# A change to a kernel

A Trainium2 kernel in raw Bass. Each change is traced through the code before it is run; then its result is given, and at the end why.

## The inputs

From the reference program:

~~~python
D_MODEL = 1024
BATCH = 1
SEQ = 256
DEPTH = 1
MEM_LEN = 256
EPS = 1e-5
NEG = -1e30
RET_HEADS = 4
RET_DK = 64
RET_DV = 128
RET_CHUNK = 128
MOBA_HEADS = 8
MOBA_HD = 64
MOBA_BLOCK = 256
MOBA_TOPK = 3
MOBA_QCHUNK = 32
MEM_HEADS = 4
MEM_HD = 128
N_BRANCH = 3
N_EXPERTS = 32
TOP_K = 4
D_FF = D_MODEL
SWIGLU_LIMIT = 7.0
SWIGLU_ALPHA = 1.702
MOE_BLOCK = 256
RET_Q = RET_HEADS * RET_DK
RET_V = RET_HEADS * RET_DV
MOBA_W = MOBA_HEADS * MOBA_HD
MEM_W = MEM_HEADS * MEM_HD
IN_SPLITS = (RET_Q, RET_Q, RET_V, RET_V, MOBA_W, MOBA_W, MOBA_W, MEM_W, N_BRANCH * D_MODEL)
D_IN = sum(IN_SPLITS)
SPLIT_POINTS = tuple(int(v) for v in np.cumsum(IN_SPLITS)[:-1])
kernel_name = "hybrid_retention_moba_memory_moe"
_drawn_inputs = setup_inputs
def setup_inputs(seed: int = 0) -> dict:
    key = jax.random.key(seed)
    ks = jax.random.split(key, 24)
    f32 = jnp.float32
    def nrm(k, shape, fan_in):
        return jax.random.normal(k, shape, f32) * (fan_in ** -0.5)
    def gain(k, shape):
        return 1.0 + 0.02 * jax.random.normal(k, shape, f32)
    L = DEPTH
    return {
        "x": jax.random.normal(ks[0], (BATCH, SEQ, D_MODEL), f32),
        "mem": jax.random.normal(ks[1], (BATCH, MEM_LEN, D_MODEL), f32),
        "g_mix": gain(ks[2], (L, D_MODEL)),
        "w_in": nrm(ks[3], (L, D_MODEL, D_IN), D_MODEL),
        "b_gate": 0.01 * jax.random.normal(ks[4], (L, N_BRANCH * D_MODEL), f32),
        "g_ret_out": gain(ks[5], (L, RET_DV)),
        "g_moba_q": gain(ks[6], (L, MOBA_HD)),
        "g_moba_k": gain(ks[7], (L, MOBA_HD)),
        "g_mem": gain(ks[8], (L, D_MODEL)),
        "w_mem_kv": nrm(ks[9], (L, D_MODEL, 2 * MEM_W), D_MODEL),
        "g_mem_q": gain(ks[10], (L, MEM_HD)),
        "g_mem_k": gain(ks[11], (L, MEM_HD)),
        "w_br_ret": nrm(ks[12], (L, RET_V, D_MODEL), RET_V),
        "w_br_moba": nrm(ks[13], (L, MOBA_W, D_MODEL), MOBA_W),
        "w_br_mem": nrm(ks[14], (L, MEM_W, D_MODEL), MEM_W),
        "w_out": nrm(ks[15], (L, D_MODEL, D_MODEL), D_MODEL),
        "g_ffn": gain(ks[16], (L, D_MODEL)),
        "w_router": nrm(ks[17], (L, D_MODEL, N_EXPERTS), D_MODEL),
        "b_router": 0.01 * jax.random.normal(ks[18], (L, N_EXPERTS), f32),
        "w_mlp1": nrm(ks[19], (L, N_EXPERTS, D_MODEL, 2 * D_FF), D_MODEL),
        "b_mlp1": 0.01 * jax.random.normal(ks[20], (L, N_EXPERTS, 2 * D_FF), f32),
        "w_mlp2": nrm(ks[21], (L, N_EXPERTS, D_FF, D_MODEL), D_FF),
        "b_mlp2": 0.01 * jax.random.normal(ks[22], (L, N_EXPERTS, D_MODEL), f32),
    }
def setup_inputs(seed=0):
    import zlib
    import numpy as np
    out = dict(_drawn_inputs(seed))
    spreads = {}
    factors = {'b_gate': 3.87,
     'g_moba_q': 11.473,
     'g_moba_k': 2.851,
     'g_mem': 4.56,
     'g_mem_q': 2.995,
     'g_mem_k': 2.812,
     'b_mlp1': 21.599,
     'b_mlp2': 24.789,
     'g_ret_out': 5.028,
     'b_router': 3.814,
     'g_ffn': 2.829}
    for name, (base, spread) in spreads.items():
        noise = np.random.default_rng([zlib.crc32(name.encode()), seed]).standard_normal(out[name].shape)
        drawn = base * np.exp(spread * noise) if base else spread * noise
        out[name] = __import__('jax').numpy.asarray(drawn.astype(out[name].dtype))
    for name, factor in factors.items():
        out[name] = (out[name] * factor).astype(out[name].dtype)
    return out
~~~

## The kernel

This version passes the check below. Parts that the changes do not touch are left out, as marked.

~~~python
import concourse.bass as bass
from concourse import mybir
# ... lines 3 to 8 stand in the diff
ACT = mybir.ActivationFunctionType
AX = mybir.AxisListType
P = 128
S = 256
TT = S // P
D = 1024
KC = D // P
# ... lines 16 to 19 left out
NE = 32
# ... lines 21 to 23 left out
SL = 64
# ... lines 25 to 54 left out
LOADS = [("up", 0, u) for u in range(W1U)]
for _j in range(1, LOOPED + 1):
    LOADS += [("up", _j, u) for u in range(W1U)] + [("down", _j - 1, v) for v in range(W2U)]
SLOTS_N = 10
SINGLE_ITEMS = 4
APART = [LOADS[3], LOADS[11]]
FIRST = [load for load in LOADS[:SLOTS_N + len(APART)] if load not in APART]
# ... lines 62 to 69 stand in the diff
SLOT = {load: HOMES[n] for n, load in enumerate(FIRST)}
SLOT.update({load: HOMES[n % SLOTS_N] for n, load in enumerate(LOADS[LATER:])})
FIRST_IN = {SLOT[load]: load for load in FIRST}
def held_before(n):
    return FIRST[n - LATER] if n - LATER < SLOTS_N else LOADS[n - SLOTS_N]
# ... lines 75 to 79 left out
    loaded[SLOT[_load]] += not (in_pairs(_load) and _load[2] % 2)
    LANDED[_load] = loaded[LANDED_AT[_load]]
LAST_DOWN = [HOMES[(len(LOADS) + v - LATER) % SLOTS_N] for v in range(W2U)]
# ... lines 83 to 89 stand in the diff
HEADS = [("moba", h) for h in range(MOBA_H)] + [("mem", h) for h in range(MEM_H)]
NH = len(HEADS)
SLOTS = ["mv", "rg"] + [f"gate{i}" for i in range(6)]
# ... lines 93 to 95 left out
def schedule():
# ... lines 97 to 146 left out
    steps += [("half", "out1")] + tasks(*[("xT", t, 1) for t in tiles]) + [("route",)]
    assert not rest and sorted(s[1] for s in steps if s[0] == "split") == SPLIT_UNITS
    return steps
LATE = [("cnt",), ("off",), ("tabT",), ("tab",)]
# ... lines 151 to 163 stand in the diff
STEPS = schedule()
TASKS = {s[1:]: n for n, s in enumerate([s for s in STEPS if s[0] == "task"])}
N_TASKS = len(TASKS)
# ... lines 167 to 195 left out
def build(nc, a, out):
    ctx = ExitStack()
    with ctx:
        def sem(name):
            return ctx.enter_context(nc.semaphore(name))
        def sb(name, shape, dt=F32, scope=ctx):
            return scope.enter_context(nc.sbuf_tensor(name, shape, dt))
# ... lines 203 to 268 left out
        XG = sb("XG", [P, KC, SL])
        R = sb("R", [P, 512])
        first = ExitStack()
        AT = sb("AT", [P, KC, SL], scope=first)
        Y = sb("Y", [P, 512], scope=first)
        first.close()
# ... lines 275 to 280 stand in the diff
        MG = sb("MG", [P, TT, NE])
        lg = sb("lg", [P, TT, NE])
        row_tile = sb("row_tile", [P, FF2])
        b2s = row_tile[0:NE, 0:D]
# ... lines 285 to 289 left out
        X = sb("X", [P, TT, D])
# ... lines 291 to 295 left out
        ident, before, ones, slotn = (misc[:, i * P:(i + 1) * P] for i in range(4))
# ... lines 297 to 307 left out
        rowgain = gains[:, 3 * KC + 5:].rearrange("p (h c o) -> p h c o", h=2, o=1)
# ... lines 309 to 312 left out
        spare = sb("spare", [1, 4])
        v8 = sb("v8", [P, TT, 8])
# ... lines 315 to 321 stand in the diff
        parts_lg = ohw[:, :, :, :].rearrange("p t k e -> p (t k e)")
        SS = parts_lg.rearrange("p (t s) -> p t s", t=TT)
        rt = sb("rt", [NE, 96])
        selw = sb("selw", [NE, 2, MAX_ITEMS])
        tabT = sb("tabT", [NE, 2, S])
        PG = sb("PG", [P, 2, TT, MAX_ITEMS])
        posi, gi = PG[:, 0, :, :], PG[:, 1, :, :]
        posm, G = posi[:, :, 0:NE], gi[:, :, 0:NE]
# ... lines 330 to 347 left out
        banks = [PS[:, i * 512:(i + 1) * 512] for i in range(8)]
# ... lines 349 to 353 left out
        half_used, half_in = sem("half_used"), [sem(f"half_in{i}") for i in range(len(HALVES))]
        first_half = {load: sem(f"first_half{i}") for i, load in enumerate(TWO_ROWS)}
        apart_in = {(load, c): sem(f"apart_in{i}{c}") for i, load in enumerate(APART) for c in range(2)}
        first_rows, first_xt, first_xg = sem("first_rows"), sem("first_xt"), sem("first_xg")
        first_ga, pos0_done, pos_done = sem("first_ga"), sem("pos0_done"), sem("pos_done")
# ... lines 359 to 389 left out
        rout = sem("rout")
        rexp = sem("rexp")
        b1h, b1l, b1_cut = sem("b1h"), sem("b1l"), sem("b1_cut")
        zeroed = sem("zeroed")
        up_used, down_used = sem("up_used"), sem("down_used")
        sg_done = sem("sg_done")
        ss_mat = sem("ss_mat")
        st_pe, st_act = sem("st_pe"), sem("st_act")
        ga_pe, rows_act, xt_pe, xg = sem("ga_pe"), sem("rows_act"), sem("xt_pe"), sem("xg")
        swi = sem("swi")
        sgm = sem("sgm")
        tr_pe, at = sem("tr_pe"), sem("at")
# ... lines 402 to 417 left out
        def late_in_sbuf(eng, key):
            n = LATE.index(key)
            eng.wait_ge(late_read[n % 2], n // 2 + 1)
# ... lines 421 to 452 left out
        def _(sp):
            w1, w2 = a["w_mlp1"][0], a["w_mlp2"][0]
            def load_w1_half(e, u, tile, landed):
                rows = w1[e, 512 * (u // 2):512 * (u // 2) + 512, :].rearrange("e (p k) n -> p (e k) n", k=4)
                sp.dma_start(tile.rearrange("p (k n) -> p k n", k=2), rows[:, 2 * (u % 2):2 * (u % 2) + 2, :]).then_inc(landed, 16)
            def load_w1_row(load, c, tile, landed):
                _, j, u = load
                rows = w1[j, 512 * (u // 2):512 * (u // 2) + 512, :].rearrange("(p k) n -> p k n", k=4)
# ... lines 461 to 465 left out
            def load_w2_rows(e, v, tile, k0, n, landed):
                rows = w2[e, 4 * v * P:(4 * v + 4) * P, :].rearrange("e (p k) n -> p (e k) n", k=4)
                sp.dma_start(tile[:, k0 * D:(k0 + n) * D].rearrange("p (k n) -> p k n", k=n), rows[:, k0:k0 + n, :]).then_inc(landed, 16)
            def load_apart(load, c, h):
                _, j, u = load
                rows = w1[j, 512 * (u // 2):512 * (u // 2) + 512, :].rearrange("(p k) n -> p k n", k=4)
# ... lines 472 to 484 left out
            for m, (g, hk) in enumerate(UNITS):
# ... lines 486 to 521 left out
                if m == UNITS_DONE[GI["cv"]] + 2:
                    sp.wait_ge(task_done, TASKS[("qT", "ck", 1)] + 1)
                    for part in range(2):
                        for half in range(2):
                            rows = b1raw[64 * part + 32 * half:64 * part + 32 * half + 32, :]
# ... lines 527 to 609 left out
                    tile, landed, _ = weight_tile("up", j, u)
# ... lines 611 to 614 left out
                    tile, landed, _ = weight_tile("down", j - 1, v)
# ... lines 616 to 621 left out
            for v in range(W2U):
                kind, j, u = LOADS[len(LOADS) + v - SLOTS_N]
                sp.wait_ge(*((up_used, W1U * j + u + 1) if kind == "up" else (down_used, W2U * j + u + 1)))
# ... lines 625 to 631 left out
            for t in range(TT):
                sp.wait_ge(end_dve, t + 1)
                sp.dma_start(out[0, t * P:(t + 1) * P, 512:D], acc[:, t, 512:D]).then_inc(out_dma, 16)
            sp.wait_ge(out_dma, 16 * 4)
        @block.gpsimd
        def _(pool):
            def normalised(h):
# ... lines 639 to 642 left out
                for it in range(TT):
                    cols = SCORE_COLS[it] if HEADS[h][0] == "moba" else slice(it * S, (it + 1) * S)
                    ins = pool.tensor_scalar(probs[h % 4][:, cols], probs[h % 4][:, cols], smx[:, 3, 2 * h + it:2 * h + it + 1], None, ALU.mult)
                ins.then_inc(norm_done, 1)
# ... lines 647 to 652 stand in the diff
        @block.scalar
        def _(act):
            def roots(name, count, n):
# ... lines 656 to 680 left out
            def mix_high(m):
# ... lines 682 to 687 left out
                act.activation(mix_high_part(m)[:, :], raw[m % MIX_RING][:, :], ACT.Copy).then_inc(wh_done, 1)
# ... lines 689 to 691 left out
            act.activation(hTh[:, :, :], hTf, ACT.Copy).then_inc(hTh_done, 1)
            for step in STEPS:
                if step[0] == "split":
                    if step[1] != EARLY_SPLIT:
                        mix_high(step[1])
                    if step[1] == SPLIT_UNITS[1]:
                        for t in range(TT):
# ... lines 699 to 701 left out
                            act.activation(sq, X[:, t, :], ACT.Square, accum_out=stat[:, 0, t:t + 1]).then_inc(sq_done, 1)
# ... lines 703 to 726 left out
                elif step[0] == "group":
# ... lines 728 to 744 left out
                    elif g in V:
                        if g == "cv":
                            act.wait_ge(b1_in, 64)
                            act.activation(b1_high, b1raw[64:P, :], ACT.Copy).then_inc(b1_cut, 1)
# ... lines 749 to 762 left out
                else:
# ... lines 764 to 771 left out
                    elif kind == "pT":
# ... lines 773 to 777 left out
                        act.activation(PT[h % 4][:, 0:n], b[:, 0:n], ACT.Copy).then_inc(read_sem(key), 1)
                    elif kind == "pv":
                        br, c = key[1:]
                        act.wait_ge(task_done, TASKS[key] + 1)
                        act.activation(oTp[br][0][:, c, :], b[:, 0:S], ACT.Copy).then_inc(part_high, 1)
# ... lines 783 to 787 left out
                    elif kind == "yT":
                        n, t = key[1:]
                        act.wait_ge(task_done, TASKS[key] + 1)
                        act.activation(hTh[:, 4 * n:4 * n + 4, t * P:(t + 1) * P], b.rearrange("p (c s) -> p c s", s=P),
                                       ACT.Copy).then_inc(part_high, 1)
# ... lines 793 to 804 left out
                if step == ("group", "br_moba0"):
# ... lines 806 to 808 left out
                    act.activation(b1s[:, :], b1raw[:, :], ACT.Copy).then_inc(b1h, 1)
                if step == ("group", "br_mem1"):
                    load_table(ACT.Sqrt, 1)
                for n, t in {("half", "out0"): [(0, 0), (0, 1)], ("half", "out1"): [(1, 0)], ("task", "xT", 0, 1): [(1, 1)]}.get(step, []):
                    act.wait_ge(x2_done, TT * n + t + 1)
                    act.wait_ge(sq_done, sum(SQUARES[:-1]) + TT * n + t)
                    act.activation(squares[:, :], X[:, t, 512 * n:512 * n + 512], ACT.Square,
                                   accum_out=stat[:, 1, 8 + TT * n + t:9 + TT * n + t]).then_inc(sq_done, 1)
            def gathered_rows(i):
# ... lines 818 to 827 stand in the diff
                    act.activation(e4[:, t, :], v8[:, t, 0:4], ACT.Exp, bias=nv[:, t:t + 1],
                                   accum_out=se[:, t:t + 1]).then_inc(rexp, 1)
                load_table(ACT.Sigmoid, 3)
            def output_rows(i):
                act.wait_ge(down_used, W2U * (i + 1))
                act.activation(Y[:, :], banks[2], ACT.Copy).then_inc(yc, 1)
            def scatter_matrix(i):
                act.wait_ge(st_pe, i + 1)
                act.activation(ST[:, :], banks[6][:, 0:S], ACT.Copy).then_inc(st_act, 1)
            def activations(j):
                act.wait_ge(tr_pe, j + 1)
                act.activation(AT[:, :, :].rearrange("p (h c) s -> p h c s", h=2),
                               banks[5].rearrange("p (c h s) -> p h c s", h=2, s=SL), ACT.Copy).then_inc(at, 1)
# ... lines 841 to 860 left out
            act.activation(STL[0:SL, :], banks[6][0:SL, :], ACT.Copy).then_inc(st_act, 1)
            for n in range(2):
                act.activation(STL[SL:P, n * S:(n + 1) * S], banks[6][SL:P, (1 - n) * S:(2 - n) * S], ACT.Copy).then_inc(st_act, 1)
            act.wait_ge(tr_pe, j + 1)
            act.activation(AT2.rearrange("p (h c) s -> p h c s", h=2),
                           banks[1].rearrange("p (c h s) -> p h c s", h=2, s=SL), ACT.Copy).then_inc(at, 1)
            act.wait_ge(down_used, W2U * j)
            act.activation(Y[0:SL, :], banks[2][0:SL, :], ACT.Copy).then_inc(yc, 1)
            act.activation(Y2[SL:P, :], banks[2][SL:P, :], ACT.Copy).then_inc(yc, 1)
            act.wait_ge(down_used, W2U * (j + 1))
            act.activation(Y[SL:P, :], banks[0][SL:P, :], ACT.Copy).then_inc(yc, 1)
            for t in range(TT):
                act.wait_ge(sc_pe, 4 * (j - 1) + 2 * t + 1)
                act.activation(acc[:, t, 0:512], banks[LAST_BANK[t, 0]], ACT.Copy).then_inc(end_act, 1)
# ... lines 875 to 878 left out
        def _(dve):
            def linked(ins, s, value):
                ins.then_inc(s, 1)
                dve.wait_ge(s, value)
# ... lines 883 to 887 left out
            def row_roots(name):
# ... lines 889 to 891 left out
                dve.scalar_tensor_tensor(eps2[:, e:e + TT], sd, EPS, sd, ALU.mult, ALU.mult).then_inc(eps2_done, 1)
            def with_gain(src, k0, k1, c):
                dve.tensor_tensor(hTf[:, k0:k1, :], src[:, k0:k1, :],
                                  gcol[:, c + k0:c + k1].rearrange("p (c o) -> p c o", o=1).to_broadcast([P, k1 - k0, S]),
                                  ALU.mult).then_inc(hTf_done, 1)
# ... lines 897 to 916 left out
            for step in STEPS:
# ... lines 918 to 943 left out
                if step[0] in ("group", "half", "evac"):
# ... lines 945 to 981 left out
                    elif g.startswith("gate"):
# ... lines 983 to 985 left out
                        for t in range(TT):
                            ins = dve.scalar_tensor_tensor(gate_homes[i][:, t, :], P2[:, t, :], rx[:, t:t + 1], gate_bias[:, 512 * i:512 * i + 512],
# ... lines 988 to 990 left out
                    elif g.startswith("br_"):
                        n, br = int(g[-1]), g[3:-1]
                        gate = 2 * {"ret": 0, "moba": 1, "mem": 2}[br] + n
                        half = slice(512 * n, 512 * n + 512)
# ... lines 995 to 1006 left out
                    elif g.startswith("out"):
                        n = int(g[-1])
                        half = slice(512 * n, 512 * n + 512)
                        rows = {("half", "out0"): [0, 1], ("half", "out1"): [0, 1]}.get(step, [])
# ... lines 1011 to 1028 left out
                elif kind == "ret_s":
# ... lines 1030 to 1036 left out
                    dve.tensor_tensor(retS[h % 2], b[:, 0:384], decay[:, 384 * h:384 * h + 384], ALU.mult).then_inc(done, 1)
                elif kind == "ret_o":
# ... lines 1039 to 1041 left out
                    dve.tensor_reduce(stat[:, 0, 16 * i:16 * i + 4], sq[:, 0:512].rearrange("p (g d) -> p g d", d=RET_DV),
                                      AX.X, ALU.add).then_inc(ss_done, 1)
                    r = reciprocal_roots(f"ret{hp}", 4)
                    dve.tensor_tensor(o_ret[:, :, 256 * hp:256 * hp + 256].rearrange("p t (h d) -> p t h d", d=RET_DV),
                                      b.rearrange("p (t h d) -> p t h d", t=TT, d=RET_DV),
                                      r.rearrange("p (t h o) -> p t h o", t=TT, o=1).to_broadcast([P, TT, 2, RET_DV]),
                                      ALU.mult).then_inc(done, 1)
                elif kind == "sc":
# ... lines 1050 to 1065 left out
                    else:
                        linked(dve.tensor_reduce(smx[:, 0, cols], b.rearrange("p (t s) -> p t s", s=S), AX.X, ALU.max),
                               max_done, 2 * h + 1)
                        dve.tensor_scalar(smx[:, 1, cols], smx[:, 0, cols], -1.0, None, ALU.mult).then_inc(max_done, 1)
# ... lines 1070 to 1087 left out
                elif kind == "xT":
                    t, kk = key[1:]
                    if t == 1:
                        dve.wait_ge(task_done, TASKS[key] + 1)
                        dve.tensor_tensor(mT[:, 4 * kk:4 * kk + 4, P:S], blocks,
                                          fcol[:, 4 * kk:4 * kk + 4].rearrange("p (c o) -> p c o", o=1).to_broadcast([P, 4, P]),
                                          ALU.mult).then_inc(done, 1)
                    if (t, kk) == (1, 0):
                        dve.wait_ge(bcast_in, 16 * N_BCAST)
                    if (t, kk) == (1, 1):
                        dve.wait_ge(sq_done, sum(SQUARES))
                        i = NORMS.index("x2")
                        dve.tensor_tensor(stat[:, 0, 16 * i:16 * i + TT], stat[:, 1, 8:8 + TT], stat[:, 1, 10:10 + TT], ALU.add)\
                            .then_inc(ss_done, 1)
                        dve.wait_ge(lg_parts, 1)
                        dve.tensor_copy(parts_lg, banks[2][:, 0:S]).then_inc(lg_copied, 1)
# ... lines 1104 to 1110 stand in the diff
                for t in range(TT):
                    dve.scalar_tensor_tensor(lg[:, t, :], banks[3][:, t * NE:(t + 1) * NE], r[:, t:t + 1], brt[:, :],
                                             ALU.mult, ALU.add).then_inc(rout, 1)
                dve.wait_ge(rout, RI["lg1"])
                for t in range(TT):
                    dve.max(v8[:, t, :], lg[:, t, :]).then_inc(rout, 1)
                dve.wait_ge(rout, RI["max1"])
                dve.tensor_tensor(mg0[:, :], lg[:, :, 0], v8[:, :, 3], ALU.is_ge).then_inc(rout, 1)
                for t in range(TT):
                    dve.max_index(i8[:, t, :], v8[:, t, :], lg[:, t, :]).then_inc(rout, 1)
                dve.wait_ge(pos0_done, 1)
                linked(dve.scalar_tensor_tensor(posm0[:, :], banks[3][:, P:P + TT], 1.0, mg0[:, :], ALU.add, ALU.mult), rout, RI["pm0"])
                for t in range(TT):
                    dve.tensor_scalar(SG[:, t, :], slotn[:, 0:SL], posm0[:, t:t + 1], rx2[:, t:t + 1],
                                      ALU.is_equal, ALU.mult).then_inc(sg_done, 1)
                linked(dve.tensor_copy(i8f[:, :, :], i8[:, :, :]), rout, RI["if"])
                for t in range(TT):
# ... lines 1128 to 1147 stand in the diff
                                         se[:, TT:2 * TT].rearrange("p (t o) -> p t o", o=1).to_broadcast([P, TT, 4]), ALU.mult),
                       rout, RI["w4"])
                for t in range(TT):
                    dve.tensor_tensor(ohw[:, t, :, :], oh[:, t, :, :],
                                      e4[:, t, :].rearrange("p (k o) -> p k o", o=1).to_broadcast([P, 4, NE]),
                                      ALU.mult).then_inc(rout, 1)
# ... lines 1154 to 1164 stand in the diff
                                      ALU.is_equal, ALU.mult).then_inc(ss_mat, 1)
            def gathered(i):
                dve.wait_ge(xt_pe, i + 1)
                dve.tensor_tensor(XG[:, :, :].rearrange("p (h c) s -> p h c s", h=2),
                                  banks[4].rearrange("p (c h s) -> p h c s", h=2, s=SL),
                                  rowgain.to_broadcast([P, 2, 4, SL]), ALU.mult).then_inc(xg, 1)
            def add(i, q):
                t, n = q // 2, q % 2
                dve.wait_ge(sc_pe, 4 * i + (q + 1))
                half = slice(512 * n, 512 * n + 512)
                if isinstance(i, int) and (i, q) == (0, 0):
                    dve.wait_ge(up_used, W1U * APART[1][1] + APART[1][2] + 1)
                before_it = X if isinstance(i, int) and i == 0 else acc
                dve.tensor_tensor(acc[:, t, half], before_it[:, t, half], scatter_bank(t, n), ALU.add).then_inc(sc_add, 1)
            def late_task(key):
                kind, b, done = key[0], late_bank(key), late_read[LATE.index(key) % 2]
                if kind == "cnt":
                    dve.wait_ge(late_done, LATE.index(key) + 1)
                    dve.tensor_copy(rt[:, 0:1], b[0:NE, 0:1]).then_inc(done, 1)
                    late_in_sbuf(dve, key)
                    dve.wait_ge(rout, RI["g1"])
                    linked(dve.tensor_scalar(rt[:, 1:4], thresholds[0:NE, :], rt[:, 0:1], None, ALU.is_lt), rout, RI["g3"])
                    linked(dve.tensor_reduce(rt[:, 4:5], rt[:, 1:4], AX.X, ALU.add), rout, RI["n"])
                elif kind == "tabT":
                    dve.wait_ge(late_done, LATE.index(key) + 1)
                    dve.tensor_copy(tabT[:, :, :], b[0:NE, :].rearrange("p (a s) -> p a s", a=2)).then_inc(done, 1)
                elif kind == "off":
                    dve.wait_ge(late_done, LATE.index(key) + 1)
                    linked(dve.tensor_copy(rt[:, 5:6], b[0:NE, 0:1]), rout, RI["off"])
                    dve.tensor_copy(items[0:1, MAX_ITEMS:MAX_ITEMS + 1], b[0:1, 2:3]).then_inc(done, 1)
                    linked(dve.tensor_scalar(rt[:, 6:9], iota32[0:NE, 0:3], rt[:, 5:6], None, ALU.add), rout, RI["offr"])
                    sel = [rt[:, 16 + 16 * r:32 + 16 * r] for r in range(3)]
                    for r in range(3):
                        dve.tensor_scalar(sel[r], iota32[0:NE, 0:16], rt[:, 6 + r:7 + r], rt[:, 1 + r:2 + r], ALU.is_equal, ALU.mult)\
                            .then_inc(rout, 1)
                    dve.wait_ge(rout, RI["s3"])
                    linked(dve.tensor_tensor(selw[:, 0, NE:], sel[0], sel[1], ALU.add), rout, RI["t1"])
                    linked(dve.tensor_tensor(selw[:, 0, NE:], selw[:, 0, NE:], sel[2], ALU.add), rout, RI["t2"])
                    linked(dve.scalar_tensor_tensor(selw[:, 1, NE:], sel[1], 2.0, sel[0], ALU.mult, ALU.add), rout, RI["u1"])
                    linked(dve.scalar_tensor_tensor(selw[:, 1, NE:], sel[2], 3.0, selw[:, 1, NE:], ALU.mult, ALU.add), rout, RI["u2"])
                    dve.tensor_scalar(selw[:, 1, NE:], selw[:, 1, NE:], -float(SL), None, ALU.mult).then_inc(rout, 1)
                    dve.tensor_copy(selw[:, 0, 0:NE], ident[0:NE, 0:NE]).then_inc(rout, 1)
                    dve.memset(selw[:, 1, 0:NE], 0.0).then_inc(rout, 1)
                elif kind == "tab":
                    dve.wait_ge(late_done, LATE.index(key) + 1)
                    m = MAX_ITEMS - NE
                    dve.tensor_copy(posi[:, :, NE:], b[:, 0:2 * m].rearrange("p (t j) -> p t j", t=TT)).then_inc(rout, 1)
                    dve.tensor_copy(gi[:, :, NE:], b[:, 2 * m:4 * m].rearrange("p (t j) -> p t j", t=TT)).then_inc(rout, 1)
                    dve.tensor_copy(bsel[:, NE:], b[:, 4 * m:5 * m]).then_inc(rout, 1)
                    dve.tensor_copy(items[0:1, 0:NE], iota32[0:1, :]).then_inc(rout, 1)
                    dve.tensor_copy(items[0:1, NE:MAX_ITEMS], b[0:1, 5 * m:6 * m]).then_inc(done, 1)
            def body(j):
                looped = not isinstance(j, int)
                if looped or j >= 2:
# ... lines 1219 to 1224 stand in the diff
                bias_rows(j + 1)
                gated_unit(j)
                for key in [] if looped else LATE_DVE.get((j, END), []):
                    late_task(key)
                gathered(j + 1)
            def gated_unit(j):
# ... lines 1231 to 1234 left out
                dve.scalar_tensor_tensor(lin, lin, 1.0, glu, ALU.add, ALU.mult).then_inc(swi, 1)
                dve.wait_ge(swi, 4 * j + 3)
                dve.wait_ge(sgm, j + 1)
# ... lines 1238 to 1245 stand in the diff
            n_items = number_of_items(dve)
            with dve.Fori(LATE_END + 1, n_items - 1) as j:
                body(j)
# ... lines 1249 to 1257 left out
            for t in range(TT):
                dve.wait_ge(sc_pe, 4 * (j - 1) + 2 * t + 2)
                dve.tensor_tensor(acc[:, t, 512:D], acc[:, t, 512:D], banks[LAST_BANK[t, 1]], ALU.add).then_inc(end_dve, 1)
        @block.tensor
        def _(pe):
            def keep_warm(count, b):
                for _ in range(count):
                    pe.transpose(b[:, 0:P], ident, ident)
            def biases(i):
                pe.wait_ge(sg_done, 3 * (i + 1) if not isinstance(i, int) or i else 1)
# ... lines 1268 to 1273 left out
            for step in STEPS:
                if step[0] in ("split", "exp", "sums", "silu", "gates", "evac", "route"):
                    continue
                if step[0] in ("group", "half", "rest"):
# ... lines 1278 to 1330 left out
                    for t, hk in order:
# ... lines 1332 to 1334 left out
                        for kk in range(4):
                            k = 4 * hk + kk
                            rows = slice(t * P, (t + 1) * P)
# ... lines 1338 to 1442 left out
                if key[0] == "xT" and key[2] == 1:
# ... lines 1444 to 1454 left out
                    if kk == 1:
                        mm.then_inc(lg_parts, 1)
                        keep_warm(4, banks[0])
                        pe.wait_ge(lg_copied, 1)
                        for t in range(TT):
                            mm = pe.matmul(banks[3][:, t * NE:(t + 1) * NE], parts_lg[:, t * P:(t + 1) * P], fold,
                                           start=True, stop=True)
# ... lines 1462 to 1473 stand in the diff
                pe.matmul(banks[2][:, NE:2 * NE], ones, MG[:, 0, :], start=True, stop=False)
                pe.matmul(banks[2][:, NE:2 * NE], before, MG[:, 1, :], start=False, stop=True).then_inc(pos_done, 1)
            def late_task(key):
                kind, b, n = key[0], late_bank(key), LATE.index(key)
                if n >= 2:
                    pe.wait_ge(late_read[n % 2], n // 2)
                if kind == "cnt":
                    for t in range(TT):
                        mm = pe.matmul(b[0:NE, 0:1], MG[:, t, :], ones[:, 0:1], start=(t == 0), stop=(t == 1))
                elif kind == "tabT":
                    pe.wait_ge(rout, RI["g1"])
                    for t in range(TT):
                        pe.transpose(b[0:NE, t * P:(t + 1) * P], posm[:, t, :], ident)
                        mm = pe.transpose(b[0:NE, S + t * P:S + (t + 1) * P], G[:, t, :], ident)
                elif kind == "off":
                    pe.wait_ge(rout, RI["n"])
                    pe.matmul(b[0:NE, 0:1], before[0:NE, 0:NE], rt[:, 4:5], start=True, stop=True)
                    mm = pe.matmul(b[0:1, 2:3], ones[0:NE, 0:1], rt[:, 4:5], start=True, stop=True)
                elif kind == "tab":
                    pe.wait_ge(rout, RI["sz"])
                    late_in_sbuf(pe, ("tabT",))
                    m = MAX_ITEMS - NE
                    for t in range(TT):
                        rows = slice(t * P, (t + 1) * P)
                        pe.matmul(b[:, t * m:(t + 1) * m], tabT[:, 0, rows], selw[:, 0, NE:], start=True, stop=False)
                        pe.matmul(b[:, t * m:(t + 1) * m], ones[0:NE, :], selw[:, 1, NE:], start=False, stop=True)
                        pe.matmul(b[:, (2 + t) * m:(3 + t) * m], tabT[:, 1, rows], selw[:, 0, NE:], start=True, stop=True)
                    pe.matmul(b[:, 4 * m:5 * m], fourfold, selw[:, 0, NE:], start=True, stop=True)
                    mm = pe.matmul(b[0:1, 5 * m:6 * m], iotap[0:NE, :], selw[:, 0, NE:], start=True, stop=True)
                mm.then_inc(late_done, 1)
            def gather(i):
                pe.wait_ge(sg_done, 3 * i + 2)
                for t in range(TT):
                    for n in range(2):
                        mm = pe.matmul(banks[3][n * SL:(n + 1) * SL, :], SG[:, t, :], X[:, t, n * 512:(n + 1) * 512],
                                       start=(t == 0), stop=(t == 1))
                mm.then_inc(ga_pe, 1)
            def token_transposes(i):
                pe.wait_ge(rows_act, i + 1)
# ... lines 1513 to 1538 stand in the diff
                    tile, landed, count = weight_tile("up", j, u)
                    if load in HALVES:
                        pe.wait_ge(half_in[HALVES.index(load)], 16)
                    if load in TWO_ROWS:
# ... lines 1543 to 1564 left out
            def down(j, v):
                tile, landed, count = weight_tile("down", j, v)
                rows = [tile[:, c * D:(c + 1) * D] for c in range(4)]
                if isinstance(j, int) and ("down", j, v) in HALVES:
                    pe.wait_ge(half_in[HALVES.index(("down", j, v))], 16)
# ... lines 1570 to 1583 left out
            def scatter(i):
                pe.wait_ge(yc, i + 1)
                pe.wait_ge(st_act, i + 1)
                for t in range(TT):
                    for n in range(2):
                        rows = slice(n * SL, (n + 1) * SL)
                        with_b2 = isinstance(i, int) and i - B2_ITEM == 2 * t + n
                        if with_b2:
                            pe.wait_ge(b2_in, 16)
                            pe.matmul(scatter_bank(t, n), tabT[:, 1, t * P:(t + 1) * P], b2s[:, n * 512:n * 512 + 512], start=True, stop=False)
                        pe.matmul(scatter_bank(t, n), ST[rows, t * P:(t + 1) * P], Y[rows, :], start=not with_b2, stop=True).then_inc(sc_pe, 1)
            def body(j):
                looped = not isinstance(j, int) or j >= 2
                later = looped or j >= 1
# ... lines 1598 to 1609 stand in the diff
                    pe.wait_ge(sc_add, 4 * (j - 1))
                gather(j + 1)
                if isinstance(j, int):
                    for key in LATE_PE.get((j, END), []):
                        late_task(key)
                    if j == LATE_END:
                        late_in_sbuf(pe, LATE[-1])
                if later:
# ... lines 1618 to 1623 stand in the diff
                biases(j + 1)
# ... lines 1625 to 1631 stand in the diff
            n_items = number_of_items(pe)
            with pe.Fori(LOOPED, n_items - 1) as j:
                body(j)
            j = n_items - 1
            pe.wait_ge(xg, j + 1)
# ... lines 1637 to 1653 left out
            def last_pair(item):
                for n in range(2):
                    half = (n + item) % 2
                    rows = slice(half * SL, (half + 1) * SL)
# ... lines 1658 to 1685 left out
def kernel(x, mem, g_mix, w_in, b_gate, g_ret_out, g_moba_q, g_moba_k, g_mem, w_mem_kv, g_mem_q, g_mem_k, w_br_ret, w_br_moba,
# ... lines 1687 to 1694 left out
    rows = arrays["g_ffn"][0].reshape(2, P, 4).transpose(1, 0, 2).reshape(P, KC)
# ... lines 1696 to 1709 left out
~~~

## The check

Each version is built for the chip and then run in the instruction-level simulator with its race detector on. The run must end, and the outputs must be finite and agree with the reference within bounds. A version can fail by a data race, a semaphore race, a deadlock, NaN or inf, wrong values, a read of memory that it has not written, or a refusal by the build. The simulator fills memory that was never written with NaN and refuses most reads of bytes that still belong to an earlier tile. The race detector takes semaphore waits and drains, with what follows from them, as order. Queue order serves between TensorE's matmuls and transposes, except in the row-tile case below; on another engine it does not order a compute instruction's write after an earlier compute instruction's read, whatever the distance. It also counts as data races, when nothing orders them, two engines on one PSUM bank and 32-partition quadrant, reads included; two matmuls from different row tiles of one tiling mode into one bank and quadrant; and two Pool instructions in which different Q7 cores both read or both write the same 16 partitions, the cores being counted from each operand's start partition. A wait on an engine's compute instruction covers its earlier compute instructions. Most reads of SBUF or PSUM bytes last written under another tensor's name are refused, padding included.

## Change 1, to the kernel above

~~~diff
--- before.py
+++ after.py
@@ -3,6 +3,7 @@
 from contextlib import ExitStack
 F32 = mybir.dt.float32
 F32R = mybir.dt.float32r
+BF16 = mybir.dt.bfloat16
 I32 = mybir.dt.int32
 U32 = mybir.dt.uint32
 ALU = mybir.AluOpType
@@ -62,8 +63,8 @@
 HOMES = [2, 3, 0, 1, 4, 5, 6, 7, 8, 9]
 LATER = SLOTS_N + len(APART)
 TWO_ROWS = [LOADS[i] for i in (4, 5, 6, 7)]
-HALVES = [LOADS[LATER + i] for i in (0, 1, 2)]
-HALF_RELEASED = FIRST[:3]
+HALVES = [LOADS[LATER + i] for i in range(4)]
+HALF_RELEASED = FIRST[:4]
 PAIRS_END = 27
 B2_BEFORE = LOADS[LATER + SLOTS_N]
 LAST_BANK = {(0, 0): 4, (0, 1): 3, (1, 0): 7, (1, 1): 5}
@@ -83,7 +84,7 @@
 IDLE_SLOT = SLOT[("down", NE - 4, 0)]
 assert not {*LAST_DOWN, IDLE_SLOT} & {SLOT[load] for load in LOADS[-IU:]} and IDLE_SLOT not in LAST_DOWN
 assert all(SLOT[load] % 2 == load[2] % 2 for load in LOADS[LATER:])
-assert [load[0] for load in HALVES] == ["up", "up", "down"] and all(load[0] == "up" for load in TWO_ROWS + APART)
+assert [load[0] for load in HALVES] == ["up", "up", "down", "down"] and all(load[0] == "up" for load in TWO_ROWS + APART)
 Q_GROUPS = ["rqk", "mq", "mk", "cq", "ck"]
 SCORE_COLS = [slice(0, P), slice(P, 384)]
 RQK_BANKS = (0, 1, 4, 5)
@@ -151,13 +152,13 @@
 B2_ITEM = 2
 END = IU
 LATE_END = 3
-LATE_PE = {(0, 2): LATE[1:3], (LATE_END, END): LATE[3:]}
+LATE_PE = {(0, 2): LATE[0:1], (1, 0): LATE[1:3], (LATE_END, END): LATE[3:]}
 LATE_DVE = {(LATE_END, END): LATE[3:]}
 NORMS = ["x", "mq", "mk", "mem", "cq", "ck", "ret0", "ret1", "x2"]
 SQUARES = [2, 1, 1, 2, 1, 1, 1, 1, 4]
 SUMS = [0, 1, 1, 0, 1, 1, 1, 1, 1]
-ROUTE = ["lg0", "lg1", "max0", "max1", "mg0", "mi0", "mi1", "pm0", "if", "oh0", "oh1", "nv", "m0", "m1", "pm", "rse", "w4", "ow0", "ow1",
-         "g0", "g1", "g3", "n", "off", "offr", "s1", "s2", "s3", "t1", "t2", "u1", "u2", "u3", "si", "sz",
+ROUTE = ["lg0", "lg1", "max0", "max1", "mg0", "mi0", "mi1", "pm0", "if", "oh0", "oh1", "nv", "m0", "m1", "rse", "w4", "ow0", "ow1",
+         "g0", "g1", "pm", "g3", "n", "off", "offr", "s1", "s2", "s3", "t1", "t2", "u1", "u2", "u3", "si", "sz",
          "posi", "gi", "bsel", "it"]
 PARTS = [s[1:] for s in schedule() if s[0] == "task" and s[1] in ("pv", "oT", "yT")]
 RI = {n: i + 1 for i, n in enumerate(ROUTE)}
@@ -275,6 +276,7 @@
         before_AT = sb("before_AT", [P, D])
         SG = sb("SG", [P, TT, SL])
         ST = sb("ST", [P, S])
+        before16, ones16 = (ST[:, :].bitcast(BF16)[:, i * P:(i + 1) * P] for i in range(2))
         BL = sb("BL", [P, 2 * SL], F32R)
         half_rows = sb("half_rows", [P, 2 * SL])
         oh = sb("oh", [P, TT, 4, NE])
@@ -315,7 +317,7 @@
         i8 = sb("i8", [P, TT, 8], U32)
         i8f = sb("i8f", [P, TT, 8])
         nv = sb("nv", [P, TT])
-        mg0, posm0 = sb("mg0", [P, TT]), sb("posm0", [P, TT])
+        mg0, posm0 = sb("mg0", [P, TT], BF16), sb("posm0", [P, TT])
         e4 = sb("e4", [P, TT, 4])
         se = sb("se", [P, 2 * TT])
         ohw = sb("ohw", [P, TT, 4, NE])
@@ -647,6 +649,9 @@
             for h in range(NH):
                 normalised(h)
             pool.wait_ge(y_done, 4)
+            pool.tensor_copy(before16, before).then_inc(zeroed, 1)
+            pool.tensor_copy(ones16, ones).then_inc(zeroed, 1)
+            pool.wait_ge(zeroed, 2)
             for q in range(4):
                 for half in range(2):
                     pool.memset(half_rows[32 * q:32 * q + 32, half * SL:(half + 1) * SL], float(q % 2 == half)).then_inc(zeroed, 1)
@@ -818,10 +823,10 @@
                 act.wait_ge(ga_pe, i + 1)
                 act.activation(R[:, :], banks[3], ACT.Copy).then_inc(rows_act, 1)
             def first_gathered_rows():
-                act.wait_ge(first_ga, 1)
-                act.activation(R[0:SL, 0:256], banks[3][0:SL, 0:256], ACT.Copy).then_inc(first_rows, 1)
-                act.wait_ge(ga_pe, 1)
-                act.activation(R[SL:P, :], banks[2][SL:P, :], ACT.Copy).then_inc(rows_act, 1)
+                for c, b, gathered, copied in ((0, banks[3], first_ga, first_rows), (2, banks[6], ga_pe, rows_act)):
+                    act.wait_ge(gathered, 1)
+                    act.activation(R[:, :].rearrange("p (x c) -> p x c", c=4)[:, :, c:c + 2],
+                                   b[:, 0:256].rearrange("p (x c) -> p x c", c=2), ACT.Copy).then_inc(copied, 1)
             def slot_weights():
                 act.wait_ge(rout, RI["nv"])
                 for t in range(TT):
@@ -1104,7 +1109,7 @@
                         reciprocal_roots("x2", TT)
             def route():
                 r = stat[:, 2, 16 * NORMS.index("x2"):]
-                dve.wait_ge(zeroed, 8)
+                dve.wait_ge(zeroed, 10)
                 dve.wait_ge(bsel_in, 16)
                 bias_rows(0)
                 dve.wait_ge(logits_done, 1)
@@ -1128,20 +1133,12 @@
                     dve.tensor_tensor(oh[:, t, :, :], iota32.rearrange("p (o e) -> p o e", o=1).to_broadcast([P, 4, NE]),
                                       i8f[:, t, 0:4].rearrange("p (k o) -> p k o", o=1).to_broadcast([P, 4, NE]),
                                       ALU.is_equal).then_inc(rout, 1)
-                dve.wait_ge(first_ga, 1)
-                dve.tensor_copy(R[0:SL, 256:512], banks[6][0:SL, 0:256]).then_inc(first_rows, 1)
                 dve.tensor_scalar(nv[:, :], v8[:, :, 0], -1.0, None, ALU.mult).then_inc(rout, 1)
-                first_gathered()
+                first_gathered(0, banks[4], first_xt, first_xg)
                 dve.wait_ge(rout, RI["oh1"])
                 for t in range(TT):
                     dve.tensor_reduce(MG[:, t, :], oh[:, t, :, :].rearrange("p k e -> p e k"), AX.X, ALU.add).then_inc(rout, 1)
-                dve.wait_ge(xt_pe, 1)
-                dve.tensor_tensor(XG[:, :, :].rearrange("p (h c) s -> p h c s", h=2)[:, 1, :, :],
-                                  banks[5][:, 0:256].rearrange("p (c s) -> p c s", s=SL),
-                                  rowgain[:, 1, :, :].to_broadcast([P, 4, SL]), ALU.mult).then_inc(xg, 1)
-                dve.wait_ge(pos_done, 1)
-                linked(dve.scalar_tensor_tensor(posm, banks[2][:, 0:TT * NE].rearrange("p (t e) -> p t e", t=TT), 1.0,
-                                                MG[:, :, :], ALU.add, ALU.mult), rout, RI["pm"])
+                first_gathered(2, banks[5], xt_pe, xg)
                 dve.wait_ge(rexp, TT)
                 linked(dve.reciprocal(se[:, TT:2 * TT], se[:, 0:TT]), rout, RI["rse"])
                 linked(dve.tensor_tensor(e4[:, :, :], e4[:, :, :],
@@ -1154,11 +1151,14 @@
                 dve.wait_ge(rout, RI["ow1"])
                 for t in range(TT):
                     dve.tensor_reduce(G[:, t, :], ohw[:, t, :, :].rearrange("p k e -> p e k"), AX.X, ALU.add).then_inc(rout, 1)
-            def first_gathered():
-                dve.wait_ge(first_xt, 1)
-                for c in (0, 2):
-                    dve.tensor_tensor(XG[:, c:c + 2, :], banks[4][:, c * SL:(c + 2) * SL].rearrange("p (c s) -> p c s", s=SL),
-                                      rowgain[:, 0, c:c + 2, :].to_broadcast([P, 2, SL]), ALU.mult).then_inc(first_xg, 1)
+                dve.wait_ge(pos_done, 1)
+                linked(dve.scalar_tensor_tensor(posm, banks[2][:, 0:TT * NE].rearrange("p (t e) -> p t e", t=TT), 1.0,
+                                                MG[:, :, :], ALU.add, ALU.mult), rout, RI["pm"])
+            def first_gathered(c, b, turned, copied):
+                dve.wait_ge(turned, 1)
+                dve.tensor_tensor(XG[:, :, :].rearrange("p (h c) s -> p h c s", h=2)[:, :, c:c + 2, :],
+                                  b[:, 0:256].rearrange("p (c h s) -> p h c s", h=2, s=SL),
+                                  rowgain[:, :, c:c + 2, :].to_broadcast([P, 2, 2, SL]), ALU.mult).then_inc(copied, 1)
             def scatter_matrix(i, matrix):
                 for t in range(TT):
                     dve.tensor_scalar(matrix[:, t, :], slotn, posi[:, t, bass.ds(i, 1)], gi[:, t, bass.ds(i, 1)],
@@ -1219,6 +1219,9 @@
                     for q in range(4):
                         add(j - 2, q)
                 dve.wait_ge(up_used, W1U * j + 1)
+                if not looped and j == 1:
+                    late_task(("off",))
+                    late_task(("tabT",))
                 if looped or j >= 1:
                     scatter_matrix(j - 1, SS)
                 gather_matrix(j + 1)
@@ -1238,8 +1241,6 @@
                 dve.tensor_tensor(act_t, lin, sig, ALU.mult).then_inc(swi, 1)
             route()
             late_task(("cnt",))
-            late_task(("off",))
-            late_task(("tabT",))
             for j in range(LATE_END + 1):
                 body(j)
             dve.wait_ge(rout, RI["bsel"])
@@ -1462,12 +1463,11 @@
                         mm.then_inc(logits_done, 1)
                         pe.wait_ge(b1h, 1)
                         biases(0)
-                        keep_warm(4, banks[2])
+                        keep_warm(2, banks[2])
             def first_positions():
                 pe.wait_ge(rout, RI["mg0"])
-                pe.matmul(banks[3][:, P:P + 1], before, mg0[:, 0:1], start=True, stop=True)
-                pe.matmul(banks[3][:, P + 1:P + 2], ones, mg0[:, 0:1], start=True, stop=False)
-                pe.matmul(banks[3][:, P + 1:P + 2], before, mg0[:, 1:2], start=False, stop=True).then_inc(pos0_done, 1)
+                pe.matmul(banks[3][:, P:P + TT], before16, mg0[:, :], start=True, stop=False)
+                pe.matmul(banks[3][:, P + 1:P + TT], ones16, mg0[:, 0:1], start=False, stop=True).then_inc(pos0_done, 1)
             def positions():
                 pe.wait_ge(rout, RI["m1"])
                 pe.matmul(banks[2][:, 0:NE], before, MG[:, 0, :], start=True, stop=True)
@@ -1513,26 +1513,26 @@
                 for c in range(4):
                     mm = pe.transpose(banks[4][:, c * P:(c + 1) * P], R[:, c:512:4], ident)
                 mm.then_inc(xt_pe, 1)
-            def half_transposes(n, b):
-                rows = slice(n * SL, (n + 1) * SL)
-                for c in range(4):
-                    mm = pe.transpose(b[:, c * SL:(c + 1) * SL], R[rows, c:512:4], ident[rows, rows])
+            def half_transposes(c0, b):
+                for c in range(2):
+                    mm = pe.transpose(b[:, c * P:(c + 1) * P], R[:, c0 + c:512:4], ident)
                 return mm
             def first_gather():
-                for t in range(TT):
-                    pe.wait_ge(sg_done, 2 + t)
-                    for half, b in enumerate((banks[3], banks[6])):
-                        mm = pe.matmul(b[0:SL, 0:256], SG[:, t, :], X[:, t, 256 * half:256 * half + 256], start=(t == 0), stop=(t == 1))
-                mm.then_inc(first_ga, 1)
-                for t in range(TT):
-                    if t:
-                        pe.wait_ge(first_rows, 2)
-                        half_transposes(0, banks[4]).then_inc(first_xt, 1)
-                    mm = pe.matmul(banks[2][SL:P, :], SG[:, t, :], X[:, t, 512:D], start=(t == 0), stop=(t == 1))
-                mm.then_inc(ga_pe, 1)
+                for c, b, gathered in ((0, banks[3], first_ga), (2, banks[6], ga_pe)):
+                    for t in range(TT):
+                        if c == 0:
+                            pe.wait_ge(sg_done, 2 + t)
+                        elif t:
+                            pe.wait_ge(first_rows, 1)
+                            half_transposes(0, banks[4]).then_inc(first_xt, 1)
+                        for n in range(2):
+                            mm = pe.matmul(b[n * SL:(n + 1) * SL, 0:256], SG[:, t, :],
+                                           X[:, t, n * 512:(n + 1) * 512].rearrange("p (x c) -> p x c", c=4)[:, :, c:c + 2],
+                                           start=(t == 0), stop=(t == 1))
+                    mm.then_inc(gathered, 1)
             def first_other_half():
                 pe.wait_ge(rows_act, 1)
-                half_transposes(1, banks[5]).then_inc(xt_pe, 1)
+                half_transposes(2, banks[5]).then_inc(xt_pe, 1)
             def up(j, u):
                 load = ("up", j, u) if isinstance(j, int) else None
                 if load not in APART:
@@ -1598,12 +1598,11 @@
                 if not isinstance(j, int) or j:
                     pe.wait_ge(xg, j + 1)
                 for u in range(W1U):
-                    if isinstance(j, int) and j == 0 and u < 3:
-                        pe.wait_ge(*((first_xg, 1), (first_xg, 2), (xg, 1))[u])
+                    if isinstance(j, int) and j == 0 and u < 2:
+                        pe.wait_ge((first_xg, xg)[u], 1)
                     up(j, u)
-                    if isinstance(j, int) and (j, u) == (0, 0):
+                    if isinstance(j, int) and (j, u) == (0, 2):
                         positions()
-                        late_task(("cnt",))
                     for key in [] if looped else LATE_PE.get((j, u), []):
                         late_task(key)
                 if looped:
@@ -1618,6 +1617,8 @@
                     pe.wait_ge(at, j)
                     for v in range(W2U):
                         down(j - 1, v)
+                    if not looped:
+                        late_in_sbuf(pe, ("tabT",))
                     scatter_transposes(j - 1)
                 token_transposes(j + 1)
                 act_transposes(j, banks[5])
@@ -1625,7 +1626,7 @@
                 if later:
                     scatter(j - 1)
             first_positions()
-            keep_warm(4, banks[2])
+            keep_warm(3, banks[2])
             first_gather()
             for j in range(LOOPED):
                 body(j)
~~~

### Trace

1. Diff inventory.
   - `BF16` is added. `HALVES` and `HALF_RELEASED` go from 3 to 4 loads; the assert follows.
   - `LATE_PE`: cnt now at (0,2), off and tabT at (1,0). `ROUTE`: "pm" moves behind "g1".
   - `before16`, `ones16` become bf16 views of `ST`; `mg0` becomes bf16; Pool makes two copies; `zeroed` is awaited at 10.
   - ACT `first_gathered_rows`: two strided copies into `R` from banks 3 and 6.
   - DVE `route`: the bank 6 copy is gone, `first_gathered(c, ...)` runs twice, posm goes last. DVE off and tabT move into body(1).
   - PE: `first_positions`, `half_transposes`, `first_gather`, the waits in `body`, `positions` after u=2, and a new wait before `scatter_transposes`.

2. Load constants. With four up units and two down units per item, LOADS[12..15] are up 2/2, up 2/3, down 1/0 and down 1/1, so the assert holds. FIRST[:4] is up 0/0, 0/1, 0/2, 1/0, in PE order. HOMES[3]=1 is odd, as v=1 requires. `half_in` is sized by `len(HALVES)`, and `down` tests membership generically. The SP emission and the `half_used` increment are left out; the fourth release comes from up(1,0), whose own data stands earlier in LOADS, so no cycle shows.

3. bf16 counts. `ST` is 256 fp32, so 512 bf16 columns; the views take 0:128 and 128:256. Does PE read them before they are written? Pool increments `zeroed` twice, waits for 2, then makes eight memsets: 10. DVE waits for 10 before producing mg0, and PE waits `RI["mg0"]`. The values are zeros and ones, exact in bf16. `AT` and `Y` are 512 floats each, and `before_AT` covers just those 1024, so `ST` lies past that overlay. ACT overwrites `ST` only after `st_pe`, a later PE increment that covers the matmuls. Any scratch use of `ST` in omitted lines cannot be judged.

4. Does `first_positions` still give both counts? The first matmul starts columns 128:130, giving before·mg0 for both tiles. The second adds ones·mg0[:,0] to column 129 with start=False, whose bits the first has just set. The Trainium skill on PSUM says flag 0 adds where the bit is set. Column 128 lacks a stop of its own, but on hardware `last_mm` has no observable effect. Both operands are bf16 and the output is fp32 PSUM: legal.

5. `first_gather`, c=0. PE waits sg_done 2, then 3 (one from bias_rows, one per SG tile). Outputs are bank 3 rows 0:64 and 64:128, columns 0:256; DVE's reads of logits and positions precede SG. The moving operand is [128,128,2], 256 elements against a 2-D output of 256. Counts agree; the builder's view of unequal ranks is not printed.

6. Chain on c=2. At t=1 PE waits `first_rows` 1, turns `R[:, 0:512:4]` and `R[:, 1:512:4]` into bank 4, then ends the bank 6 group with `ga_pe`. Could ACT's second write to interleaved `R` columns race those transposes? ACT waits `ga_pe`, raised by a later PE instruction, so it is ordered. `R[n*64+s, 4x+c]` equals the layout that `gather` leaves, and "p (c h s)" with c=2 matches the 256 columns. XG slices [P,2,2,64] match the broadcast gain.

7. Waits at the ups. u=0 needs k 0,1 of h=0: `first_xg` 1. u=1 needs k 2,3: `xg` 1. u=2 and u=3 use h=1, ready after both. Can PE stall at u=1? `xg` needs `xt_pe` from `first_other_half`, whose call is in omitted lines, evidently within `up`. Before, it had to precede the wait at u=2; now it must precede u=1. A call in up(0,0) is safe, one in up(0,1) would hang; the printed lines do not decide this.

8. DVE order. nv is issued before the `first_xt` wait, so ACT's `slot_weights` cannot block. m0 and m1 precede the `xt_pe` wait. `pos_done` is awaited after g1, while PE reaches `positions` after up(0,2), which needs only xg 1 and weights. No cycle. Bank 2 is next written by down(0) after `at` 1, which follows DVE's gated_unit(0), later than the posm read.

9. ROUTE numbering: execution gives m1, rse, w4, ow0, ow1, g0, g1, pm, then cnt's g3 and n; this matches. On `rout`, tabT on PE waits only `g1` yet transposes posm, written at g1+1. Is that a race? off runs just before it on PE and waits `RI["n"]`, three past g1, so pm is covered.

10. Late tasks. cnt follows `positions` at (0,2), and MG is covered by m1. DVE cnt waits late_done 1. At (1,0) off needs n, and tabT needs late_read[0] at 1. DVE body(1) waits up_used 5, then late_done 2 and 3, without needing anything PE issues later. PE's `looped` is true for integer j≥2 only, so (1,0) is reached.

11. Late banks: `late_bank` is left out. Would tabT's bank now meet `scatter_transposes(0)`? The added `late_in_sbuf(pe, ("tabT",))` waits late_read[0]≥2, and DVE read off earlier, so both reads precede it. cnt after `first_other_half` is also after `rows_act`, closing ACT's read of bank 6. `tabT` is next read by b2 at item 2 and by tab, both later.

12. Overwrites. SS shares `ohw`, but body(1) comes after DVE waited `RI["g1"]`. Bank 5's DVE read is closed by xg 1, and bank 4's by first_xg 1, before their next PE writes. SG is rewritten only after up_used 1, beyond `first_gather`.

13. Weighing. No printed line yields a certain fault. The riskiest new access is tabT's read of posm on a g1 wait, closed by `pe.wait_ge(rout, RI["n"])` in off. Open risks are the unseen call of `first_other_half`, `late_bank`, and the mixed-rank matmul. The forecast is a pass.

Verdict before the run: it passes the check (chance of passing: 72 in 100).

### Result

The version passed the check. It also gave the right result on a Trainium2 chip.

## Why change 1 passed

A near version failed with a data race:

~~~text
RaceCondition: Serialization hazard (Pool instruction with Q7 core 2 writing SBUF partitions 32-47 then Pool instruction with Q7 core 0 writing SBUF partitions 32-47): the earlier instruction is Pool instruction #31 and engine Pool is only synchronized with Pool instructions through #29 when the current instruction issues; two Q7 cores both reading, or both writing, the same 16 SBUF partitions at the same time can corrupt data and hang the Pool engine (seen on trn2 hardware). Make the Pool engine wait for the earlier instruction's completion before it issues the current one.
Earlier instruction:
[cut]
~~~

From that version to this one:

~~~diff
--- before.py
+++ after.py
@@ -652,4 +652,5 @@
             pool.tensor_copy(before16, before).then_inc(zeroed, 1)
             pool.tensor_copy(ones16, ones).then_inc(zeroed, 1)
+            pool.wait_ge(zeroed, 2)
             for q in range(4):
                 for half in range(2):
~~~

The riskiest place is Pool's switch of start partition. `pool.tensor_copy(before16, before)` and `pool.tensor_copy(ones16, ones)` write all 128 partitions from partition 0, so Q7 core 2 writes partitions 32-47. The memsets write `half_rows[32 * q:32 * q + 32, ...]`. Cores are counted from the operand's start partition, so at q=1 core 0 writes partitions 32-47.

The bytes differ, `ST` against `half_rows`, but the rule in the check and the message concerns partitions: two Q7 cores both writing the same 16 partitions must be ordered by a wait or an explicit drain. Queue order on Pool does not serve. The Trainium skill's GPSIMD page says consecutive Pool instructions are no barrier between the cores.

`pool.wait_ge(zeroed, 2)` closes it. Each copy increments `zeroed` once, and no memset has incremented it yet, so 2 means both copies are complete.

The near version lacks only that line. Its message has core 2, then core 0, writing 32-47, the earlier instruction being #31 with Pool synchronised only through #29. #31 is likely the second copy and the later one a q=1 memset; the cut message does not name the pair. The memsets need no wait among themselves: the two halves of one q use the same cores, and different q use different partitions. DVE's `dve.wait_ge(zeroed, 10)` comes too late to order Pool against itself.

The trace in hindsight. The outcome was reached without the decisive check. Step 3 counted "Pool increments `zeroed` twice, waits for 2, then makes eight memsets: 10", which is right, but used it only for PE's reads and never mapped Q7 cores to partitions. Step 13 ranked `posm` as riskiest and did not mention Pool.

Step 10 is false in "true for integer j≥2 only": `not isinstance(j, int) or j >= 2` is also true for a register j. (1,0) is still reached.

Steps 7, 8 and 11 leaned on left-out lines: the call of `first_other_half`, `late_bank`, and the banks used by `up`. The pass shows no hang or reported race there, and that the build takes the matmul of unequal ranks in step 5.

To carry over. When Pool compute instructions with different start partitions are put next to each other, map each one's Q7 cores to partitions from its own start, and look for a completion wait or an explicit drain between any two in which different cores write the same 16 partitions, even when the tensors differ.
